# A change to a kernel

A Trainium2 kernel in Tile for eight cores. Each change is traced through the code before it is run; then its result is given, and at the end why.

## The inputs

From the reference program:

~~~python
D_MODEL = 1024
BATCH = 1
SEQ = 512
DEPTH = 2
HEAD_DIM = 64
N_SLOTS = 8
DILATED_GROUPS = ((128, 1), (512, 4), (2048, 16))
N_GROUPS = len(DILATED_GROUPS)
HALF_SPAN = 64
BLK = 64
ATT_WIDTH = N_SLOTS * HEAD_DIM
QKV_WIDTH = N_GROUPS * 3 * ATT_WIDTH
ALIBI_MAX = 8.0
POOL_WINDOWS = (2, 4, 8, 16)
POOL_GROUP = 128
POOL_WIDTH = len(POOL_WINDOWS) * POOL_GROUP
IN_WIDTH = QKV_WIDTH + POOL_WIDTH + 2 * D_MODEL
D_FF = -(-8 * D_MODEL // (3 * 256)) * 256
ALPHA = (2 * DEPTH) ** 0.25
BETA = (8 * DEPTH) ** -0.25
LN_EPS = 1e-5
N_MOD = 6
kernel_name = "hybrid_dilated_attn_pool_deepnorm_adaln"
_drawn_inputs = setup_float32
def setup_float32(seed: int = 0) -> dict:
    key = jax.random.key(0)
    ks = jax.random.split(key, 20)
    f32 = jnp.float32
    nrm = lambda k, shape, s: jax.random.normal(k, shape, f32) * s
    L = DEPTH
    return {
        "x": nrm(ks[0], (BATCH, SEQ, D_MODEL), 1.0),
        "c": nrm(ks[1], (BATCH, D_MODEL), 1.0),
        "w_ada": nrm(ks[2], (L, D_MODEL, N_MOD * D_MODEL), 0.2 * D_MODEL ** -0.5),
        "b_ada": nrm(ks[3], (L, N_MOD * D_MODEL), 0.01),
        "w_in": nrm(ks[4], (L, D_MODEL, IN_WIDTH), D_MODEL ** -0.5),
        "w_pool_mix": nrm(ks[5], (L, len(POOL_WINDOWS), POOL_GROUP, POOL_GROUP), POOL_GROUP ** -0.5),
        "pool_scale": 1.0 + nrm(ks[6], (L, POOL_WIDTH), 0.1),
        "w_att_out": nrm(ks[7], (L, ATT_WIDTH, D_MODEL), ATT_WIDTH ** -0.5),
        "w_pool_out": nrm(ks[8], (L, POOL_WIDTH, D_MODEL), POOL_WIDTH ** -0.5),
        "w_o": nrm(ks[9], (L, D_MODEL, D_MODEL), BETA * D_MODEL ** -0.5),
        "ln1_g": 1.0 + nrm(ks[10], (L, D_MODEL), 0.05),
        "ln1_b": nrm(ks[11], (L, D_MODEL), 0.02),
        "w_ffn_in": nrm(ks[12], (L, D_MODEL, 2 * D_FF), D_MODEL ** -0.5),
        "w_ffn_out": nrm(ks[13], (L, D_FF, D_MODEL), BETA * D_FF ** -0.5),
        "ln2_g": 1.0 + nrm(ks[14], (L, D_MODEL), 0.05),
        "ln2_b": nrm(ks[15], (L, D_MODEL), 0.02),
    }
def setup_float32(seed=0):
    import zlib
    import numpy as np
    out = dict(_drawn_inputs(seed))
    spreads = {}
    factors = {'b_ada': 6.908}
    for name, (base, spread) in spreads.items():
        noise = np.random.default_rng([zlib.crc32(name.encode()), seed]).standard_normal(out[name].shape)
        drawn = base * np.exp(spread * noise) if base else spread * noise
        out[name] = __import__('jax').numpy.asarray(drawn.astype(out[name].dtype))
    for name, factor in factors.items():
        out[name] = (out[name] * factor).astype(out[name].dtype)
    return out
def setup_inputs():
    return {k: jnp.asarray(v).astype(jnp.bfloat16) for k, v in setup_float32(0).items()}
~~~

## The kernel

This version passes the check below. Parts that the changes do not touch are left out, as marked.

~~~python
import contextlib
import itertools
import numpy as np
import ml_dtypes
import concourse.bass as bass
import concourse.tile as tile
from concourse import mybir
BF = mybir.dt.bfloat16
F32 = mybir.dt.float32
ALU = mybir.AluOpType
AF = mybir.ActivationFunctionType
AX = mybir.AxisListType
# ... lines 13 to 31 left out
def _tables():
# ... lines 33 to 61 left out
    for wi, w in enumerate(WINDOWS):
        big = np.zeros((512, 512), np.float64)
        for t in range(512):
            lo, hi = max(t - w // 2, 0), min(t + w // 2, 512)
# ... lines 66 to 75 left out
def kernel(tc, ins, outs):
# ... lines 77 to 83 left out
    eye_d = nc.inline_tensor(eye_np, name="eye")
    pid = nc.sync.partition_id()
    V, A, G, T = nc.vector, nc.scalar, nc.gpsimd, nc.tensor
    with contextlib.ExitStack() as stack:
# ... lines 88 to 91 left out
        rot = stack.enter_context(tc.sbuf_pool(name="rot", bufs=2))
        psp = stack.enter_context(tc.psum_pool(name="psp", bufs=8))
        def ps(name, shape=(128, 512), dt=F32):
            return psp.tile(list(shape), dt, name=name, tag="ps")
# ... lines 96 to 98 left out
        eye = cst.tile([128, 128], BF, name="eye")
        A.dma_start(out=eye[:], in_=eye_d[:, :])
        xin = act.tile([64, D], BF, name="xin")
        nc.sync.dma_start(out=xin[:], in_=ins["x"][0])
        def load_ada(l, ms):
            t = ada[l]
            for m in ms:
                nc.sync.dma_start(out=t[:, m * D : (m + 1) * D], in_=ins["w_ada"][l][:, m * D : (m + 1) * D])
# ... lines 107 to 118 left out
        QK = ((0, 0, 0), (64, 1, 0), (128, 0, 1), (192, 1, 1), (256, 2, 0), (320, 2, 1))
        def load_qk(l, which):
            v, qkv = w_in_view(l)
            if len(w_in) == l:
                w_in.append(wts.tile([128, 8, 896], BF, name=f"w_in{l}", tag="w_in"))
            t = w_in[l]
            for lo, g, j in which:
                nc.sync.dma_start(out=t[:, :, lo : lo + 64], in_=qkv[:, :, g, j, bass.ds(pid * 64, 64)])
# ... lines 127 to 158 left out
        def load_fi(l, i):
            if len(w_fi) == l:
                w_fi.append(wts.tile([128, 8, 2, 352], BF, name=f"w_fi{l}", tag="w_fi", bufs=1))
            v = ins["w_ffn_in"][l].rearrange("(k p) (a n) -> p k a n", p=128, a=2)
            for a in range(2):
                k = slice(4 * i, 4 * i + 4)
                nc.sync.dma_start(out=w_fi[l][:, k, a, :], in_=v[:, k, a, bass.ds(pid * 352, 352)])
        def load_fo(l):
            t = wts.tile([128, 3, D], BF, name=f"w_fo{l}", tag="w_fo", bufs=1)
            for i in range(3):
                n = 96 if i == 2 else 128
                nc.sync.dma_start(out=t[0:n, i, :], in_=ins["w_ffn_out"][l][128 * i : 128 * i + n])
            w_fo.append(t)
        ngate = [0]
        def dma_gate(src):
            t = cst.tile([1, 16], src.dtype, name=f"gate{ngate[0]}")
            ngate[0] += 1
            nc.sync.dma_start(out=t[:], in_=src)
# ... lines 177 to 204 left out
        A.activation(out=th[:], in_=ccol[:], func=AF.Tanh, scale=0.5)
        sc = cst.tile([128, 1], F32, name="sc")
        V.scalar_tensor_tensor(out=sc[:], in0=th[:], scalar=1.0, in1=ccol[:], op0=ALU.add, op1=ALU.mult)
        scb = cst.tile([128, 1], BF, name="scb")
        V.tensor_scalar(out=scb[:], in0=sc[:], scalar1=0.5, scalar2=None, op0=ALU.mult)
# ... lines 210 to 219 left out
        def mod_finish(l, lo, n, every):
            tot = cst.tile([128, 8 * n], F32, name=f"pmt{l}{lo}")
            V.tensor_reduce(out=tot[:], in_=every[:].rearrange("p r f -> p f r"), axis=AX.X, op=ALU.add)
            for m in range(lo, lo + n):
                one = 1.0 if m in (1, 2, 4, 5) else 0.0
                V.scalar_tensor_tensor(
                    out=mod[:, l, m, :], in0=tot[:, (m - lo) * 8 : (m - lo) * 8 + 8], scalar=one, in1=bada[:, l, m, :], op0=ALU.add, op1=ALU.add
                )
        kw = dict(skip_group_check=True)
        def warm(n):
            p = ps(f"warm{next(uid)}")
            for _ in range(n):
                T.matmul(p[:], eye[:], ones[:].unsqueeze(1).to_broadcast([128, 4, 128]), start=True, stop=True)
        class Exchange:
            def __init__(self, **dsts):
                self.dsts, self.names, self.inc = dsts, list(dsts), {}
                self.cm = tc.collective(replica_groups=GROUPS, shared_outs=[t[:] for t in dsts.values()], sems=len(dsts))
# ... lines 237 to 239 left out
            def send(self, name, src, **pattern):
                self.inc[name] = self.cc.remote_dma_broadcast_einops(self.dsts[name][:], src, remote_sem=self.sem(name), **pattern)
            def wait(self, name):
                self.cc.wait_inc(self.sem(name), self.inc.pop(name), acquire=[self.dsts[name][:]])
            def go(self, name, src, **pattern):
                self.send(name, src, **pattern)
# ... lines 246 to 249 left out
        def expand(name, col, tag, eng=G):
            t = cst.tile([128, 8, 32], BF, name=name, tag=tag, bufs=2)
            eng.tensor_copy(t[:], col.unsqueeze(2).to_broadcast([128, 8, 32]))
            return t
        class Prep:
            def __init__(self, name, i, g, b, s1=None, s0=None):
                self.i, self.double, self.name = i, s1 is not None, name
                if self.double:
                    gs = cst.tile([128, 8], F32, name=f"gs{i}")
                    G.tensor_tensor(out=gs[:], in0=g, in1=s1, op=ALU.mult)
                    self.ge = expand(f"ge{name}", gs[:], "ge")
                    G.tensor_copy(wcol[:, :, 0], gs[:])
                    G.tensor_tensor(out=wcol[:, :, 32], in0=bk[:, i, :], in1=s1, op=ALU.mult)
# ... lines 263 to 270 left out
            def rows(self):
                p = ps(f"rw_{self.name}", (128, 8, 128), BF)
                for k in range(8):
                    T.transpose(p[:, k, :], wcol[:, k, :], eye[:])
                t = self.rowst = cst.tile([128, 8, 128], BF, name=f"rows_{self.name}", tag="rowst", bufs=2)
                A.activation(out=t[:], in_=p[:], func=AF.Copy)
        class Boundary:
            def __init__(self, name, h, prep):
                self.name, self.h, self.p = name, h, prep
            def sums_pe(self, xres, rcv):
                yps = self.yps = ps(f"y_{self.name}", (128, 8, 32))
                T.matmul(yps[:], eye[:], xres[:], start=True, stop=False, **kw)
                for r in range(8):
                    T.matmul(yps[:], eye[:], rcv[:, r, :].rearrange("p (m t) -> p m t", m=8), start=False, stop=r == 7, **kw)
            def sums_act(self):
                self.y = rot.tile([128, 2, 8, 32], BF, name="ysq")
                A.activation(out=self.y[:, 0], in_=self.yps[:], func=AF.Copy)
                A.activation(out=self.y[:, 1], in_=self.yps[:], func=AF.Square)
            def sums_dve(self):
                self.yg = rot.tile([128, 8, 32], BF, name="yg")
                V.tensor_tensor(out=self.yg[:], in0=self.y[:, 0], in1=self.p.ge[:], op=ALU.mult)
# ... lines 292 to 295 left out
            def stats(self):
                y, sw = self.y, self.p.double and self.p.stat
                if self.p.double:
                    self.sb = ps(f"sb_{self.name}", (128, 3, 32))
                    for i in range(3):
                        for k in range(8):
                            T.matmul(self.sb[:, i, :], sw[:, i, k, :], y[:, 0, k, :], start=i + k == 0, stop=k == 7, **kw)
                st = self.st = ps(f"st_{self.name}", (128, 3, 32))
                for k in range(8):
                    T.matmul(st[:, 0:2, :], mean_w[:], y[:, :, k, :], start=k == 0, stop=k == 7, **kw)
                if self.p.double:
                    for k in range(8):
                        T.matmul(st[:, 2, :], sw[:, 3, k, :], y[:, 1, k, :], start=False, stop=k == 7, **kw)
            def small(self, n, dt=F32):
                return rot.tile([128, 32], dt, name=n)
            def chain_a(self, mid=None):
# ... lines 312 to 336 stand in the diff
                    mid()
                V.tensor_tensor(out=self.u[:], in0=sb[:, 1, :], in1=sq[:], op=ALU.mult)
                V.tensor_tensor(out=e1[:], in0=e1[:], in1=mp[:], op=ALU.subtract)
                V.tensor_tensor(out=self.u[:], in0=self.u[:], in1=e1[:], op=ALU.add)
            def chain_b(self):
                rb = self.rb = self.small("rb", BF)
                if self.p.double:
                    l2 = self.small("l2")
                    A.activation(out=l2[:], in_=self.u[:], func=AF.Ln)
                    self.r2 = self.small("r2", BF)
# ... lines 347 to 350 left out
                r = self.small("r")
# ... lines 352 to 354 left out
                V.scalar_tensor_tensor(out=mv[0:1, :], in0=self.st[0:1, 0, :], scalar=-1.0, in1=r[0:1, :], op0=ALU.mult, op1=ALU.mult)
                self.v = rot.tile([128, 8, 32], BF, name="v")
                V.tensor_tensor(out=self.v[:], in0=self.yg[:], in1=self.bc(self.rb), op=ALU.mult)
# ... lines 358 to 360 left out
            def bc(self, t):
                return t[:].unsqueeze(1).to_broadcast([128, 8, 32])
            def rows(self):
                q = self.q = ps(f"q_{self.name}", (128, 8, 32))
                for k in range(8):
                    T.matmul(q[:, k, :], self.p.rowst[:, k, :], mvs[self.h][:], start=True, stop=True)
            def output(self):
                q = self.q
                if not self.p.double:
                    o = rot.tile([128, 8, 32], BF, name="o")
                    V.tensor_tensor(out=o[:], in0=self.v[:], in1=q[:], op=ALU.add)
                    return o
                w = rot.tile([128, 8, 32], BF, name="w")
                V.tensor_tensor(out=w[:], in0=self.yg[:], in1=q[:], op=ALU.add)
                V.tensor_tensor(out=w[:], in0=w[:], in1=self.bc(self.r2), op=ALU.mult)
                h = rot.tile([128, 8, 32], BF, name="hown")
# ... lines 377 to 384 stand in the diff
                V.tensor_tensor(out=x[:], in0=cen[:], in1=self.p.ab[:], op=ALU.add)
                return x
        GATHER = dict(repeat="R p f -> S p R f")
        SCATTER = dict(rearrange="R p (S f) -> S p R f")
        def flat(t):
            return t[:].rearrange("p k t -> p (k t)")
        def h_tiles(name):
            return [act.tile([128, 8, 256], BF, name=f"hT{h}_{name}", tag=f"hT{h}", bufs=2) for h in range(2)]
        tx = ps("tx", (128, 8, 64), BF)
        for k in range(8):
            T.transpose(tx[:, k, :], xin[:, k * 128 : (k + 1) * 128], eye[0:64, 0:64])
        txv = tx[:].rearrange("p k (j f) -> p k f j", f=4)
        ey = act.tile([128, 8, 2, 64], BF, name="ey", tag="gts")
        A.activation(out=ey[:, :, 0, :].rearrange("p k (f j) -> p k f j", f=4), in_=txv, func=AF.Copy)
        A.preload_act_table_set(SET_LN)
        V.tensor_tensor(out=ey[:, :, 1, :], in0=ey[:, :, 0, :], in1=ey[:, :, 0, :], op=ALU.mult)
        pmm = mod_partial(0, 0, 2)
        dma_gate(pmm[0:1, 0:16])
        load_qk(0, QK[2:4])
        every0 = cst.tile([128, 8, 16], F32, name="every0")
        hT = h_tiles("l0")
        ex = Exchange(m=every0, h0=hT[0], h1=hT[1])
        ex.go("m", pmm[:], **GATHER)
        est = ps("est", (128, 2, 64))
        for k in range(8):
            T.matmul(est[:], mean_w[:], ey[:, k, :, :], start=k == 0, stop=k == 7)
        tA, tB = ps("tA", (128, 128), BF), ps("tB", (128, 128), BF)
        T.transpose(tA[:], rows[:, 0, :], eye[:])
        T.transpose(tB[:], rows[:, 1, :], eye[:])
        warm(12)
        emsq, ev, er = (cst.tile([128, 64], F32, name=n) for n in ("emsq", "ev", "er"))
        erb = cst.tile([128, 64], BF, name="erb")
        A.activation(out=emsq[:], in_=est[:, 0, :], func=AF.Square)
        V.scalar_tensor_tensor(out=ev[:], in0=est[:, 1, :], scalar=EPS, in1=emsq[:], op0=ALU.add, op1=ALU.subtract)
        A.activation(out=er[:], in_=ev[:], func=AF.Ln)
        A.activation(out=erb[:], in_=er[:], func=AF.Exp, scale=-0.5)
# ... lines 421 to 423 left out
        for h in range(2):
            t = slice(32 * h, 32 * h + 32)
            b832 = lambda a: a.unsqueeze(1).to_broadcast([128, 8, 32])
            ez = rot.tile([128, 8, 32], BF, name="w")
            V.tensor_tensor(out=ez[:], in0=ey[:, :, 0, t], in1=b832(est[:, 0, t]), op=ALU.subtract)
            if h == 0:
                mod_finish(0, 0, 2, every0)
            V.tensor_tensor(out=ez[:], in0=ez[:], in1=b832(erb[:, t]), op=ALU.mult)
            V.tensor_tensor(out=ez[:], in0=ez[:], in1=mod[:, 0, 1, :].unsqueeze(2).to_broadcast([128, 8, 32]), op=ALU.mult)
            hh = rot.tile([128, 8, 32], BF, name="hown")
            V.tensor_tensor(out=hh[:], in0=ez[:], in1=mod[:, 0, 0, :].unsqueeze(2).to_broadcast([128, 8, 32]), op=ALU.add)
            ex.send(f"h{h}", flat(hh), **GATHER)
        dma_gate(hh[0:1, 0, 0:16])
        load_qk(0, QK[4:6])
# ... lines 438 to 446 left out
        load_ada(0, (2, 3, 4, 5))
        load_mid(0, 1)
        for h in range(2):
            x = rot.tile([128, 8, 32], BF, name=f"xres{h}")
            V.tensor_scalar(out=x[:], in0=ey[:, :, 0, 32 * h : 32 * h + 32], scalar1=ALPHA, scalar2=None, op0=ALU.mult)
            xres.append(x)
        biasS = cst.tile([128, 1280], BF, name="biasS")
        biasT = cst.tile([128, 512], BF, name="biasT")
        def make_bias(i):
            for dst, src, n0 in (((biasS, tsd, 1024), (biasT, ttd, 256))[i],):
                for g, (a, b) in ((1, (n0, n0 + 128)), (2, (n0 + 128, n0 + 256)), (0, (0, n0))):
                    V.tensor_scalar(out=dst[:, a:b], in0=src[:, a:b], scalar1=slp[:, g : g + 1], scalar2=None, op0=ALU.mult)
        def gate_col(l, m):
            gc = cst.tile([128, 8], F32, name=f"gc{l}{m}")
            V.tensor_scalar(out=gc[:], in0=mod[:, l, m, :], scalar1=0.5, scalar2=None, op0=ALU.mult)
            return gc
        vo = [act.tile([128, 4, 128], BF, name=f"vo{g}") for g in range(3)]
# ... lines 464 to 471 left out
        V.tensor_tensor(out=prod[:, :, 2:5:2, :], in0=gb3, in1=gb3, op=ALU.mult)
        V.tensor_tensor(out=prod[:, :, 3, :], in0=gb3[:, :, 0, :], in1=gb3[:, :, 1, :], op=ALU.mult)
        psum5 = cst.tile([128, 15], F32, name="psum5")
        V.tensor_reduce(out=psum5[:], in_=prod[:].rearrange("p i j k -> p (i j) k"), axis=AX.X, op=ALU.add)
# ... lines 476 to 506 left out
        class Layer:
            def __init__(self, l):
                self.l = l
                self.kc = act.tile([64, 8, 4, 16], BF, name=f"kc{l}", tag="kc")
                self.vT0 = act.tile([128, 8, 4, 16], BF, name=f"vT0{l}", tag="vT0")
                self.vT1 = act.tile([128, 4, 8, 16], BF, name=f"vT1{l}", tag="vT1")
# ... lines 513 to 515 left out
            def inproj(self, h, b):
                self.evac(h, b, self.mm(h, b))
# ... lines 518 to 524 left out
            def evac(self, h, b, p):
# ... lines 526 to 533 left out
                elif b == 2:
                    A.activation(out=phase(qk2[0][64:128, 256 * h : 256 * h + 256]), in_=pv[0:64], func=AF.Copy)
                    V.tensor_copy(phase(qk2[1][64:128, 256 * h : 256 * h + 256]), pv[64:128])
                elif b == 3:
                    A.activation(out=self.vT0[:, :, f2, :], in_=pv, func=AF.Copy)
                elif b == 4:
                    A.activation(out=self.vT1[:, f2, :, :].rearrange("p e r j -> p r e j"), in_=pv, func=AF.Copy)
                else:
                    A.activation(out=self.gts[:, b - 5, 256 * h : 256 * h + 256], in_=p[:], func=AF.Tanh, scale=0.5)
            def maxima_b(self, half):
                q01, k01 = qk01
                q2, k2 = qk2
                if half == 0:
                    self.mx = rot.tile([128, 4], F32, name="mx")
                pB = ps(f"sB{self.l}{half}")
                for i in range(2):
                    n0, m0 = 16 + 128 * (2 * half + i), 128 * (2 * half + i)
                    T.matmul(pB[:, 256 * i : 256 * i + 128], q01[64:128, n0 : n0 + 128], k01[64:128, n0 : n0 + 128], start=True, stop=True)
                    T.matmul(pB[:, 256 * i + 128 : 256 * i + 256], q2[64:128, m0 : m0 + 128], k2[64:128, m0 : m0 + 128], start=True, stop=True)
                for i in range(2):
                    ph = 2 * half + i
                    junk = rot.tile([128, 256], BF, name="junk")
                    V.tensor_tensor_reduce(
                        out=junk[:], in0=pB[:, 256 * i : 256 * i + 256], in1=biasS[:, 1024:1280], scale=1.0,
                        scalar=-3e38, op0=ALU.add, op1=ALU.max, accum_out=self.mx[:, ph : ph + 1],
                    )
            def maxima_a(self, half):
                q01, k01 = qk01
                mx = self.mx
                pA = ps(f"sA{self.l}{half}")
                for i in range(2):
                    n0 = 16 + 128 * (2 * half + i)
                    for s in range(4):
                        T.matmul(
                            pA[32 * s : 32 * s + 32, 256 * i : 256 * i + 256],
                            q01[0:64, n0 + 32 * s : n0 + 32 * s + 32],
                            k01[0:64, 32 * s : 32 * s + 512].rearrange("d (p w) -> d p w", p=4)[:, :, 0:64],
                            start=True, stop=True,
                        )
                for i in range(2):
                    ph = 2 * half + i
                    junk = rot.tile([128, 256], BF, name="junk")
                    V.tensor_tensor_reduce(
                        out=junk[:], in0=pA[:, 256 * i : 256 * i + 256], in1=biasS[:, 256 * ph : 256 * ph + 256], scale=1.0,
                        scalar=mx[:, ph : ph + 1], op0=ALU.add, op1=ALU.max, accum_out=mx[:, ph : ph + 1],
                    )
                for i in range(2):
                    ph = 2 * half + i
                    V.tensor_scalar(
                        out=dms[ph][:, 16:144], in0=eye[:], scalar1=mx[:, ph : ph + 1], scalar2=-1.0, op0=ALU.mult, op1=ALU.mult
                    )
            def scores(self, half):
# ... lines 586 to 588 left out
                pA, pB = ps(f"tA{l}{half}"), ps(f"tB{l}{half}")
                phs = (2 * half, 2 * half + 1)
                for i, ph in enumerate(phs):
                    T.matmul(
                        pA[:, 256 * i : 256 * i + 256], eye[:], biasT[:, 64 * ph : 64 * ph + 64].unsqueeze(1).to_broadcast([128, 4, 64]),
                        start=i == 0, stop=False, **kw,
                    )
                T.matmul(
                    pB[:].rearrange("p (i n) -> p i n", i=2), eye[:], biasT[:, 256:512].unsqueeze(1).to_broadcast([128, 2, 256]),
                    start=True, stop=False, **kw,
                )
                for i, ph in enumerate(phs):
                    for c in range(4):
                        T.matmul(
                            pA[:, 256 * i + 64 * c : 256 * i + 64 * c + 64], ones[:], dms[ph][:, 32 * c : 32 * c + 64], start=False, stop=False, **kw
                        )
                    T.matmul(
# ... lines 606 to 608 left out
                for i, ph in enumerate(phs):
# ... lines 610 to 614 left out
                    for c in range(4):
                        T.matmul(
# ... lines 617 to 619 left out
                        if c % 2 == 0:
                            o, kx, qx = b[c // 2]
                            T.matmul(o, kx, qx, start=False, stop=True, **kw)
                self.pt = []
                for n, p in (("A", pA), ("B", pB)):
                    t = rot.tile([128, 512], BF, name=f"pt{n}")
# ... lines 626 to 645 stand in the diff
                for c in range(4):
                    v = (0, 1, 1, 2)[c]
                    T.matmul(pp[64:128, 128 * c : 128 * c + 128], u[:, c, :], poolm[:, 128 * v : 128 * v + 128], start=True, stop=True, **kw)
                    oc = pp[64:128, 128 * c : 128 * c + 128].rearrange("p (r f j) -> p r f j", r=2, f=4)
                    if c > 0:
                        T.matmul(oc[:, 0, :, 0:2], u[:, c - 1, :], poolm[:, 384:392], start=False, stop=True, **kw)
                    if c < 3:
                        T.matmul(oc[:, 1, :, 14:16], u[:, c + 1, :], poolm[:, 392:400], start=False, stop=True, **kw)
                A.activation(
                    out=self.ap[64:128].rearrange("p h r e j -> p h r (e j)"), in_=pp[64:128, :].rearrange("p (r h t) -> p h r t", r=8, h=2),
                    func=AF.Copy,
                )
            def values(self, half):
                l = self.l
                ptA, ptB = self.po[half]
                po, pz = ps(f"o{l}{half}", (128, 128)), ps(f"z{l}{half}", (128, 128))
                first = set()
                def mm(i, dst, lhs, cols, src):
                    key = (id(dst), i)
                    T.matmul(dst[64 * i : 64 * i + 64, cols], lhs, src, start=key not in first, stop=False, **kw)
                    first.add(key)
                for g in (1, 2):
                    for dst in (po, pz):
                        for i in range(2):
                            ph = 2 * half + i
                            lhs = vo[g][:, ph, 0:64] if dst is po else ones[:, 0:64]
                            mm(i, dst, lhs, slice(0, 128), ptB[:, 256 * i + 128 * (g - 1) : 256 * i + 128 * g])
                for c in range(4):
                    a, b = (16 if c == 0 else 0), (48 if c == 3 else 64)
                    for dst in (po, pz):
                        for i in range(2):
                            lhs = vo[0][:, c, 0:64] if dst is po else ones[:, 0:64]
                            mm(i, dst, lhs, slice(32 * c - 16 + a, 32 * c - 16 + b), ptA[:, 256 * i + 64 * c + a : 256 * i + 64 * c + b])
                rz = rot.tile([128, 128], F32, name="rz")
                V.reciprocal(rz[:], pz[:])
                for i in range(2):
                    s = slice(64 * i, 64 * i + 64)
                    V.tensor_tensor(
                        out=self.ap[0:64, half, :, i, :], in0=po[s, :].rearrange("p (r j) -> p r j", r=8),
                        in1=rz[s, :].rearrange("p (r j) -> p r j", r=8), op=ALU.mult,
                    )
            def pool_weights(self):
                l = self.l
                pmx = ps(f"pmx{l}", (128, 4, 128), BF)
                for g in range(4):
                    T.transpose(pmx[:, g, :], mix[l][:, g, :], eye[:])
                mixs = rot.tile([128, 4, 128], BF, name="mixs", bufs=1)
                V.tensor_tensor(
                    out=mixs[:], in0=pmx[:], in1=colB[:, 64 + 4 * l : 68 + 4 * l].unsqueeze(2).to_broadcast([128, 4, 128]), op=ALU.mult
                )
                self.mixs = mixs
            def pool_weights2(self):
                l = self.l
                for i in range(2):
                    p = ps(f"pw{l}{i}")
                    for r in range(4 * i, 4 * i + 4):
                        T.matmul(
                            p[64:128, 128 * (r % 4) : 128 * (r % 4) + 128], self.mixs[:, r // 2, 64 * (r % 2) : 64 * (r % 2) + 64],
                            wpo[l][:, r // 2, :], start=True, stop=True,
                        )
                    A.activation(out=wap[l][64:128, 4 * i : 4 * i + 4, :], in_=p[64:128, :].rearrange("p (r n) -> p r n", r=4), func=AF.Copy)
            def project(self, h, apR):
                l = self.l
                ya, yp = ps(f"ya{l}{h}", (128, 256)), ps(f"yp{l}{h}", (128, 256))
# ... lines 710 to 717 stand in the diff
                    )
                    uv.append(t)
# ... lines 720 to 746 stand in the diff
            return [act.tile([128, 8, 8, 32], BF, name=f"{name}{h}", tag=f"part{h}") for h in range(2)]
        def rcv_tiles(name):
            return [act.tile([128, 8, 256], BF, name=f"{name}{h}", tag=f"rcv{h}") for h in range(2)]
        def flat4(t):
            return t[:].rearrange("p s m t -> p (s m t)")
        def ffn_mm(l, h, i, a):
            n = 96 if i == 2 else 128
            hv = hT[h][:].rearrange("p r (k t) -> p r k t", k=8)
            p = ps(f"f{l}{h}{i}{a}", (128, 256))
            for k in range(8):
                T.matmul(p[0:n, :], w_fi[l][:, k, a, 128 * i : 128 * i + n], hv[:, :, k, :], start=k == 0, stop=k == 7)
            return p[0:n, :], n
        def ffn_a(pn):
            p, n = pn
            t = rot.tile([128, 256], BF, name="ft")
            A.activation(out=t[0:n, :], in_=p, func=AF.Tanh, scale=0.5)
            uu = rot.tile([128, 256], BF, name="fu")
            V.scalar_tensor_tensor(out=uu[0:n, :], in0=t[0:n, :], scalar=1.0, in1=p, op0=ALU.add, op1=ALU.mult)
            return uu
        def ffn_b(l, h, i, uu, pn, hid):
            p, n = pn
            hd = act.tile([128, 256], BF, name=f"hid{l}{h}{i}", tag=f"hid{h}{i}")
            V.tensor_tensor(out=hd[0:n, :], in0=uu[0:n, :], in1=p, op=ALU.mult)
            hid.append(hd)
        def ffn_tile(l, h, i, hid):
            uu = ffn_a(ffn_mm(l, h, i, 0))
            ffn_b(l, h, i, uu, ffn_mm(l, h, i, 1), hid)
        def ffn_terms(l, hid):
            def term(i):
                n = 96 if i == 2 else 128
                return (lambda m: w_fo[l][0:n, i, 128 * m : 128 * m + 128]), hid[i][0:n, :]
            return [term(i) for i in range(3)]
# ... lines 779 to 785 left out
        for l in range(L):
            lay = Layer(l)
            def open_a():
# ... lines 789 to 791 left out
                for h, t in enumerate(h_tiles(f"f{l}")):
# ... lines 793 to 797 left out
            if l == 0:
                lay.inproj(0, 0)
                ln_consts()
                make_stat(0)
                make_stat(1)
                for h, b in ((0, 1), (1, 0), (1, 1)):
                    lay.inproj(h, b)
                make_bias(0)
                lay.inproj(0, 2)
# ... lines 807 to 816 stand in the diff
                p01 = lay.mm(0, 1)
                pend.sums_pe(xres_old[1], ex.dsts["r1"])
                lay.evac(0, 1, p01)
                pend.sums_act()
                pend.sums_dve()
# ... lines 822 to 826 left out
                hh = pend.output()
                ex.send("h1", flat(hh), **GATHER)
                p04 = lay.mm(0, 4)
                lay.evac(0, 2, p02)
                lay.evac(0, 3, p03)
                A.preload_act_table_set(SET_EXP)
                lay.evac(0, 4, p04)
# ... lines 834 to 839 stand in the diff
                ex.wait("h1")
                ex.wait("m2")
                ex.close()
                mod_finish(1, 3, 3, ex.dsts["m2"])
                gcs = [gate_col(l, 2), gate_col(l, 5)]
                ex = open_a()
                make_stat(2)
                prep = Prep(f"1{l}", 2 * l, *bnds[2 * l], mod[:, l, 4, :], mod[:, l, 3, :])
                lay.inproj(1, 1)
# ... lines 849 to 875 stand in the diff
            ex.wait("ap0")
            wo_term = lambda m: w_o[l][:, 128 * m : 128 * m + 128]
            parts = part_tiles(f"pa{l}")
            if l == 0:
                ex.wait("m")
# ... lines 881 to 896 stand in the diff
            b0.sums_act()
            if l == 0:
                prep.rows()
                dma_gate(ex.dsts["r0"][0:1, 0, 0:16])
                load_fi(0, 1)
            b0.sums_dve()
            ex.wait("ap1")
            warm(1)
# ... lines 905 to 914 stand in the diff
            if l == 0:
                dma_gate(parts[1][0:1, 0, 6, 0:16])
# ... lines 917 to 922 stand in the diff
            hid = [[], []]
# ... lines 924 to 936 stand in the diff
            fo0 = partial_mm(f"fo{l}0", ffn_terms(l, hid[0]), 0, 2)
            b1.rows()
            hh = b1.output()
            ex.send("h1", flat(hh), **GATHER)
            partial_evac(fo0, parts[0], gcs[1])
            if l == 0:
                pmm = mod_partial(1, 0, 3)
                ex.send("m1", pmm[:], **GATHER)
                ex.wait("h1")
                ex.wait("m1")
                every1 = ex.dsts["m1"]
# ... lines 948 to 955 left out
                    tiles[f"h{h}"] = hN[h]
            else:
                fall = {}
                for h in range(2):
                    for i in range(2):
# ... lines 961 to 971 stand in the diff
                prep = Prep("20", 1, *bnds[1], mod[:, 1, 1, :], mod[:, 1, 0, :])
            else:
                prep = Prep("21", 3, lnv[:, 2, 1, :], lnv[:, 3, 1, :])
            uu = ffn_a(ffn_mm(l, 1, 0, 0))
            xres = [bds[0].residual()]
            ffn_b(l, 1, 0, uu, ffn_mm(l, 1, 0, 1), hid[1])
            prep.rows()
            uu = ffn_a(ffn_mm(l, 1, 1, 0))
            xres.append(bds[1].residual())
            ffn_b(l, 1, 1, uu, ffn_mm(l, 1, 1, 1), hid[1])
            ex.wait("r0")
# ... lines 983 to 988 stand in the diff
            bds[0].sums_act()
            uu = ffn_a(ffn_mm(l, 1, 2, 0))
            bds[0].sums_dve()
            A.preload_act_table_set(SET_LN)
            bds[0].stats()
            fb2 = ffn_mm(l, 1, 2, 1)
            last_hid = lambda: ffn_b(l, 1, 2, uu, fb2, hid[1])
# ... lines 996 to 1002 left out
            hh = bds[0].output()
            if l == 0:
                ex.send("h0", flat(hh), **GATHER)
            partial(f"fo{l}1", ffn_terms(l, hid[1]), parts[1], gcs[1])
            ex.send("r1", flat4(parts[1]), **SCATTER)
            xres_old = xres
            if l == 0:
                ex.wait("h0")
                ex.wait("r1")
                dma_gate(ex.dsts["r1"][0:1, 0, 0:16])
                load_mix(1)
# ... lines 1014 to 1020 stand in the diff
        ov = out[0].rearrange("(r j f) d -> j f r d", r=8, f=4)
        def finish(h, o):
            for i in range(2):
                fin = act.tile([32, 512], BF, name=f"fin{h}{i}", tag=f"hT{h}", bufs=2)
# ... lines 1025 to 1031 stand in the diff
                ex.send(f"o{h}{i}", fin[:], **GATHER)
        def store(h):
            for i in range(2):
                ex.wait(f"o{h}{i}")
                for e, eng in enumerate((nc.sync, nc.scalar)):
                    eng.dma_start(out=ov[:, 2 * h + e, :, 512 * i : 512 * i + 512], in_=fall[f"o{h}{i}"][16 * e : 16 * e + 16])
        finish(0, hh)
        warm(4)
        ex.wait("r1")
        bds[1].sums(xres_old[1], ex.dsts["r1"])
        store(0)
        warm(2)
        bds[1].stats()
        bds[1].chain()
# ... lines 1046 to 1052 stand in the diff
~~~

## The check

Each version is built for the chip and then run in the instruction-level simulator with its race detector on. The run must end, and the outputs must be finite and agree with the reference within bounds. A version can fail by a data race, a semaphore race, a deadlock, NaN or inf, wrong values, a read of memory that it has not written, or a refusal by the build. The simulator fills memory that was never written with NaN and refuses most reads of bytes that still belong to an earlier tile. Tile gives a tile its slot at its first write; tiles of one tag take their slots in the order in which the code first writes them, while other ready work may be reordered; a deadlock over slots is found when the kernel is built.

## Change 1, to the kernel above

~~~diff
--- before.py
+++ after.py
@@ -312,25 +312,27 @@
                 st, mv = self.st, mvs[self.h]
                 msq, v1 = self.small("msq"), self.small("v1")
                 l1 = self.l1 = self.small("l1")
-                A.activation(out=msq[:], in_=st[:, 0, :], func=AF.Square)
+                mb = self.mb = self.small("mb")
                 if not self.p.double:
+                    V.tensor_copy(mb[:], st[:, 0, :])
+                    V.tensor_tensor(out=msq[:], in0=mb[:], in1=mb[:], op=ALU.mult)
                     V.scalar_tensor_tensor(out=v1[:], in0=st[:, 1, :], scalar=EPS, in1=msq[:], op0=ALU.add, op1=ALU.subtract)
                     A.activation(out=l1[:], in_=v1[:], func=AF.Ln)
                     return
                 sb = self.sb
                 mp, c2, e1, sq = (self.small(n) for n in ("mp", "c2", "e1", "sq"))
                 self.u = self.small("u1")
-                self.mb = self.small("mb", BF)
                 V.tensor_copy(c2[:], sb[:, 0, :])
                 V.tensor_scalar(out=mv[64:65, :], in0=sb[64:65, 0, :], scalar1=-1.0, scalar2=None, op0=ALU.mult)
+                V.tensor_copy(mb[:], st[:, 0, :])
                 V.tensor_tensor(out=c2[:], in0=sb[:, 0, :], in1=c2[:], op=ALU.mult)
-                V.tensor_copy(self.mb[:], st[:, 0, :])
+                V.tensor_tensor(out=msq[:], in0=mb[:], in1=mb[:], op=ALU.mult)
+                V.tensor_tensor(out=mp[:], in0=sb[:, 2, :], in1=mb[:], op=ALU.mult)
                 V.scalar_tensor_tensor(out=v1[:], in0=st[:, 1, :], scalar=EPS, in1=msq[:], op0=ALU.add, op1=ALU.subtract)
                 A.activation(out=l1[:], in_=v1[:], func=AF.Ln)
                 A.activation(out=sq[:], in_=l1[:], func=AF.Exp, scale=0.5)
                 A.activation(out=mv[32:33, :], in_=l1[32:33, :], func=AF.Exp, scale=0.5)
                 V.tensor_scalar(out=mv[0:1, :], in0=st[0:1, 0, :], scalar1=-1.0, scalar2=None, op0=ALU.mult)
-                V.tensor_tensor(out=mp[:], in0=sb[:, 2, :], in1=self.mb[:], op=ALU.mult)
                 V.scalar_tensor_tensor(out=e1[:], in0=v1[:], scalar=self.p.c4, in1=st[:, 2, :], op0=ALU.mult, op1=ALU.add)
                 V.tensor_tensor(out=mp[:], in0=mp[:], in1=c2[:], op=ALU.add)
                 if mid is not None:
@@ -377,8 +379,10 @@
                 V.tensor_tensor(out=h[:], in0=w[:], in1=self.p.sh[:], op=ALU.add)
                 return h
             def residual(self):
+                mb = self.small("mbb", BF)
+                V.tensor_copy(mb[:], self.mb[:])
                 cen = rot.tile([128, 8, 32], BF, name="cen")
-                V.tensor_tensor(out=cen[:], in0=self.y[:, 0], in1=self.bc(self.mb), op=ALU.subtract)
+                V.tensor_tensor(out=cen[:], in0=self.y[:, 0], in1=self.bc(mb), op=ALU.subtract)
                 V.tensor_tensor(out=cen[:], in0=cen[:], in1=self.bc(self.rb), op=ALU.mult)
                 V.tensor_tensor(out=cen[:], in0=cen[:], in1=self.p.ag[:], op=ALU.mult)
                 x = rot.tile([128, 8, 32], BF, name=f"xres{self.h}")
@@ -626,20 +630,20 @@
                     A.activation(out=t[:], in_=p[:], func=AF.Exp, scale=0.125)
                     self.pt.append(t)
                 self.po[half] = self.pt
-            def transposes(self):
+            def transposes(self, i):
                 l = self.l
-                self.u = rot.tile([128, 4, 64], BF, name="u", bufs=1)
-                for i, src in enumerate((self.vT0, self.vT1)):
-                    tv = ps(f"tv{l}{i}", (128, 4, 128), BF)
-                    for c in range(4):
-                        t = src[:, 2 * c : 2 * c + 2] if i == 0 else src[:, c : c + 1]
-                        T.transpose(tv[:, c, :], t.rearrange("p a b j -> p (a b j)"), eye[:])
-                    if i == 0:
-                        A.activation(out=self.u[:], in_=tv[:, :, 64:128], func=AF.Copy)
-                        A.activation(out=vo[0][:, :, 0:64], in_=tv[:, :, 0:64], func=AF.Copy)
-                    else:
-                        A.activation(out=vo[1][:, :, 0:64], in_=tv[:, :, 0:64], func=AF.Copy)
-                        A.activation(out=vo[2][:, :, 0:64], in_=tv[:, :, 64:128], func=AF.Copy)
+                src = (self.vT0, self.vT1)[i]
+                tv = ps(f"tv{l}{i}", (128, 4, 128), BF)
+                for c in range(4):
+                    t = src[:, 2 * c : 2 * c + 2] if i == 0 else src[:, c : c + 1]
+                    T.transpose(tv[:, c, :], t.rearrange("p a b j -> p (a b j)"), eye[:])
+                if i == 0:
+                    self.u = rot.tile([128, 4, 64], BF, name="u", bufs=1)
+                    A.activation(out=self.u[:], in_=tv[:, :, 64:128], func=AF.Copy)
+                    A.activation(out=vo[0][:, :, 0:64], in_=tv[:, :, 0:64], func=AF.Copy)
+                else:
+                    A.activation(out=vo[1][:, :, 0:64], in_=tv[:, :, 0:64], func=AF.Copy)
+                    A.activation(out=vo[2][:, :, 0:64], in_=tv[:, :, 64:128], func=AF.Copy)
             def pooling(self):
                 pp = ps(f"pp{self.l}")
                 u = self.u
@@ -710,8 +714,10 @@
                 for r in range(8):
                     T.matmul(ya[:], wap[l][0:64, r, :], apR[0:64, r, :], start=r == 0, stop=r == 7)
                     T.matmul(yp[:], wap[l][64:128, r, :], apR[64:128, r, :], start=r == 0, stop=r == 7)
+                return ya, yp
+            def merge(self, h, y2):
                 uv = []
-                for a, y in enumerate((ya, yp)):
+                for a, y in enumerate(y2):
                     t = rot.tile([128, 256], BF, name=f"uv{a}")
                     V.scalar_tensor_tensor(
                         out=t[:], in0=self.gts[:, a, 256 * h : 256 * h + 256], scalar=1.0, in1=y[:], op0=ALU.add, op1=ALU.mult
@@ -720,27 +726,26 @@
                 merged = rot.tile([128, 256], BF, name="merged")
                 V.tensor_tensor(out=merged[:], in0=uv[0][:], in1=uv[1][:], op=ALU.add)
                 return merged
-        def partial_mm(name, terms, lo=0, hi=4):
+        BANKS = (((0, 1), "v"), ((2, 3), "a"), ((4, 5), "v"), ((6,), "a"), ((7,), "v"))
+        def partial_mm(name, terms, lo=0, hi=5):
             res = []
             for i in range(lo, hi):
                 p = ps(f"{name}{i}")
-                for j in range(2):
-                    m = 2 * i + j
+                for j, m in enumerate(BANKS[i][0]):
                     for n, (lhs, rhs) in enumerate(terms):
                         T.matmul(p[:, 256 * j : 256 * j + 256], lhs(m), rhs, start=n == 0, stop=n == len(terms) - 1)
                 res.append((i, p))
             return res
         def partial_evac(res, part, gc):
             for i, p in res:
-                for j in range(2):
-                    m = 2 * i + j
+                for j, m in enumerate(BANKS[i][0]):
                     dst = part[:, :, m, :]
                     src = p[:, 256 * j : 256 * j + 256].rearrange("p (s t) -> p s t", s=8)
-                    if i % 2 == 1:
+                    if BANKS[i][1] == "a":
                         A.activation(out=dst, in_=src, func=AF.Identity, scale=gc[:, m : m + 1])
                     else:
                         V.tensor_scalar(out=dst, in0=src, scalar1=gc[:, m : m + 1], scalar2=None, op0=ALU.mult)
-        def partial(name, terms, part, gc, lo=0, hi=4):
+        def partial(name, terms, part, gc, lo=0, hi=5):
             for i in range(lo, hi):
                 partial_evac(partial_mm(name, terms, i, i + 1), part, gc)
         def part_tiles(name):
@@ -807,10 +812,9 @@
                 lay.inproj(1, 2)
                 lay.maxima_b(0)
                 lay.maxima_a(0)
-                for b in (3, 4):
-                    lay.inproj(0, b)
-                    lay.inproj(1, b)
+                lay.inproj(0, 3)
                 make_bias(1)
+                lay.inproj(1, 3)
                 ex = open_a()
             else:
                 lay.inproj(0, 0)
@@ -834,6 +838,8 @@
                 pmm = mod_partial(1, 3, 3)
                 ex.send("m2", pmm[:], **GATHER)
                 lay.inproj(0, 5)
+                dma_gate(hT[1][0:1, 0, 0:16])
+                load_fi(1, 1)
                 xres.append(pend.residual())
                 lay.maxima_b(0)
                 lay.inproj(0, 6)
@@ -849,27 +855,31 @@
                 lay.inproj(1, 2)
                 lay.maxima_a(0)
                 lay.inproj(1, 3)
-                lay.inproj(1, 4)
-            lay.transposes()
+            lay.transposes(0)
             lay.scores(0)
+            if l == 0:
+                lay.inproj(0, 4)
+            lay.inproj(1, 4)
+            lay.transposes(1)
             lay.pooling()
             lay.pool_weights()
-            lay.inproj(0, 5) if l == 0 else lay.inproj(1, 0)
             lay.values(0)
             ex.send("ap0", lay.ap[:, 0].rearrange("p r e j -> p (r e j)"), **GATHER)
-            lay.maxima_b(1)
-            if l == 0:
+            dma_gate(lay.ap[0:1, 0, 0, 0, :])
+            if l == 0:
+                load_fi(0, 0)
+                lay.maxima_b(1)
+                lay.maxima_a(1)
+                lay.inproj(0, 5)
+                lay.inproj(0, 6)
+                lay.pool_weights2()
                 pmm = mod_partial(0, 2, 4)
                 ex.send("m", pmm[:], **GATHER)
+            else:
+                load_fo(1)
+                lay.inproj(1, 0)
+                lay.maxima_b(1)
                 lay.maxima_a(1)
-                lay.inproj(0, 6)
-                lay.pool_weights2()
-                dma_gate(lay.ap[0:1, 0, 0, 0, :])
-                load_fi(0, 0)
-            else:
-                lay.maxima_a(1)
-                dma_gate(lay.ap[0:1, 0, 0, 0, :])
-                load_fo(1)
                 lay.inproj(1, 5)
                 lay.pool_weights2()
                 prep.rows()
@@ -881,16 +891,16 @@
                 mod_finish(0, 2, 4, ex.dsts["m"])
                 gcs = [gate_col(l, 2), gate_col(l, 5)]
                 prep = Prep(f"1{l}", 2 * l, *bnds[2 * l], mod[:, l, 4, :], mod[:, l, 3, :])
-            mg = [lay.project(0, ex.dsts["ap0"])]
-            lay.inproj(1, 5 if l == 0 else 6)
+            mg = [lay.merge(0, lay.project(0, ex.dsts["ap0"]))]
+            lay.scores(1)
             partial(f"wo{l}0", [(wo_term, mg[0][:])], parts[0], gcs[0])
             ex.send("r0", flat4(parts[0]), **SCATTER)
-            lay.scores(1)
+            lay.inproj(1, 5 if l == 0 else 6)
+            lay.values(1)
+            ex.send("ap1", lay.ap[:, 1].rearrange("p r e j -> p (r e j)"), **GATHER)
             if l == 0:
                 lay.inproj(1, 6)
             A.preload_act_table_set(SET_LN)
-            lay.values(1)
-            ex.send("ap1", lay.ap[:, 1].rearrange("p r e j -> p (r e j)"), **GATHER)
             b0, b1 = bds = [Boundary(f"1{l}{h}", h, prep) for h in range(2)]
             ex.wait("r0")
             b0.sums_pe(xres[0], ex.dsts["r0"])
@@ -905,10 +915,11 @@
             b0.stats()
             b0.chain()
             A.preload_act_table_set(SET_EXP)
-            mg.append(lay.project(1, ex.dsts["ap1"]))
+            y2 = lay.project(1, ex.dsts["ap1"])
             b0.rows()
             hh = b0.output()
             ex.send("h0", flat(hh), **GATHER)
+            mg.append(lay.merge(1, y2))
             warm(3)
             partial(f"wo{l}1", [(wo_term, mg[1][:])], parts[1], gcs[0])
             ex.send("r1", flat4(parts[1]), **SCATTER)
@@ -917,6 +928,7 @@
                 load_fo(0)
                 ada.append(wts.tile([128, 6 * D], BF, name="ada1", tag="ada", bufs=1))
                 load_ada(1, range(3))
+                load_qk(1, QK)
             warm(4)
             ex.wait("h0")
             hT = [ex.dsts["h0"], ex.dsts["h1"]]
@@ -924,13 +936,13 @@
             ffn_tile(l, 0, 0, hid[0])
             ffn_tile(l, 0, 1, hid[0])
             ex.wait("r1")
+            uu = ffn_a(ffn_mm(l, 0, 2, 0))
             b1.sums_pe(xres[1], ex.dsts["r1"])
             b1.sums_act()
             b1.sums_dve()
-            uu = ffn_a(ffn_mm(l, 0, 2, 0))
             A.preload_act_table_set(SET_LN)
+            ffn_b(l, 0, 2, uu, ffn_mm(l, 0, 2, 1), hid[0])
             b1.stats()
-            ffn_b(l, 0, 2, uu, ffn_mm(l, 0, 2, 1), hid[0])
             b1.chain()
             A.preload_act_table_set(SET_EXP)
             parts = part_tiles(f"pf{l}")
@@ -961,11 +973,7 @@
                         pool, tag = ((wts, "w_in"), (cst, "stat"))[i]
                         fall[f"o{h}{i}"] = tiles[f"o{h}{i}"] = pool.tile([32, 8, 512], BF, name=f"fall{h}{i}", tag=tag, bufs=2)
             ex = Exchange(**tiles)
-            if l == 0:
-                dma_gate(hT[1][0:1, 0, 0:16])
-                load_ada(1, range(3, 6))
-                load_qk(1, QK)
-            partial(f"fo{l}0", ffn_terms(l, hid[0]), parts[0], gcs[1], 2, 4)
+            partial(f"fo{l}0", ffn_terms(l, hid[0]), parts[0], gcs[1], 2, 5)
             ex.send("r0", flat4(parts[0]), **SCATTER)
             if l == 0:
                 mod_finish(1, 0, 3, every1)
@@ -983,6 +991,7 @@
             if l == 0:
                 dma_gate(ex.dsts["r0"][0:1, 0, 0:16])
                 load_v(1)
+                load_ada(1, range(3, 6))
                 load_gates(1)
             bds = [Boundary(f"2{l}{h}", h, prep) for h in range(2)]
             bds[0].sums_pe(xres[0], ex.dsts["r0"])
@@ -1014,7 +1023,6 @@
                 load_mid(1, 0)
                 load_mid(1, 1)
                 load_fi(1, 0)
-                load_fi(1, 1)
                 hT = hN
                 xres = [bds[0].residual()]
                 pend = bds[1]
@@ -1025,7 +1033,7 @@
                 to = ps(f"to{h}{i}", (32, 512), BF)
                 for k in range(4):
                     T.transpose(to[:, 128 * k : 128 * k + 128], o[:, 4 * i + k, :], eye[:])
-                if i == 0:
+                if i == 1:
                     A.activation(out=fin[:], in_=to[:], func=AF.Copy)
                 else:
                     V.tensor_copy(fin[:], to[:])
@@ -1046,7 +1054,7 @@
         warm(3)
         bds[1].rows()
         hh = bds[1].output()
-        warm(2)
+        warm(1)
         finish(1, hh)
         store(1)
         ex.close()
~~~

### Trace

1. Diff in order.
 - `chain_a`: `mb` becomes an F32 tile of `rot`, made for single and double boundaries. `msq` becomes a Vector product of `mb` instead of an ACT Square of PSUM, and `mp` is computed earlier.
 - `residual`: new BF tile `mbb`, cast from `self.mb`.
 - `transposes(i)`: one source per call; `u` is created when i == 0.
 - `project` is split into `project` (PSUM `ya`, `yp`) and `merge` (tags `uv0`, `uv1`, `merged`).
 - `BANKS`: five PSUM tiles instead of four; the evacuating engine comes from the table.
 - Layer starts: `inproj` order for b = 3, 4; in layer 1 a new `dma_gate(hT[1][0:1, 0, 0:16])` and `load_fi(1, 1)`.
 - Middle: order of scores, transposes, values, maxima, weight loads; `scores(1)` comes before the wo partial.
 - `load_qk(1, QK)` is earlier, `load_ada(1, range(3, 6))` later, and one old gate is removed. `ffn_a` and `ffn_b` shift around `b1`.
 - End: `fin` engines swapped, `warm(1)`.

2. `chain_a`. Writer of `mb`: `V.tensor_copy(mb[:], st[:, 0, :])`, in both branches before the product that reads it. `mp` takes `sb[:, 2, :]` from PSUM and `mb` from SBUF. The Trainium skill's PSUM page allows a VectorE instruction one tensor input from PSUM, so the operand count is legal. `msq` has two SBUF inputs starting at partition 0, so the quadrants are equal. `mp` is next used by `mp += c2`, and `c2` is already a product by then. `mb` is per-boundary: with two `rot` slots, `b0` and `b1` each hold one until their `residual()` reads it. Is a third `mb` written before a release that comes later in code? In layer 0, `bds[0].residual()` is coded before `pend.chain...` of layer 1 and `pend.residual()` before `b0` of layer 1, so each release precedes the reuse. The single boundaries of layer 1 come after `xres.append(bds[1].residual())`. Closed.

3. `transposes`. Index 0 needs `vT0` halves 0 and 1. Layer 0 runs `inproj(0, 3)` and `inproj(1, 3)`; layer 1 has `p03` evacuated and `inproj(1, 3)`. Index 1 needs b = 4: layer 0 runs `inproj(0, 4)` then `inproj(1, 4)`; layer 1 has `p04` and `inproj(1, 4)`. `u` is written at index 0 and read in `pooling`, after both calls. `vo` is read only in `values(0)`, later. Closed.

4. `project`/`merge`. `merge(0)` reads `gts` columns 0:256 for b = 5, 6. Layer 0 evacuates both before the `ap0` wait; layer 1 does so at its start. `merge(1)` needs `inproj(1, 5)` and `inproj(1, 6)`, both coded before `y2`. Does holding `ya`, `yp` over `b0.rows()` and `output()` exhaust eight PSUM slots? After `b0.chain()` the tiles with readers still to come are `ya`, `yp` and the new `q`; `sb` and `st` are read only up to the chain. At most five or so are live. `merge` does not need a tile coded after it. Closed.

5. `BANKS`. Indices 0..4 give m = 0,1 / 2,3 / 4,5 / 6 / 7: all eight once. `partial_mm(..., 0, 2)` gives 0..3 and `partial(..., 2, 5)` gives 4..7. The evacuation loops the same tuples, so every `part[:, :, m, :]` is written before its send. The one-entry banks use only columns 0:256 and read only those.

6. Reordered middle. `scores(1)` needs `dms[2:4]` from `maxima_a(1)`; in layer 0 that runs after `values(0)`, in layer 1 after `inproj(1, 0)` and `maxima_b(1)`, both before `scores(1)`. `pt` has two generations, and `values(0)` is coded before `scores(1)`. `make_bias(1)` still precedes `scores(0)`. The gate on `lay.ap[0:1, 0, 0, 0, :]` follows `values(0)`, which writes that partition and half. Closed.

7. Weight loads. `load_fi(1, 1)` finds `len(w_fi) == 2`, because `load_fi(1, 0)` at the end of layer 0 appended the tile; it fills k = 4..7, first read by `ffn_mm(1, ...)`. `load_qk(1, QK)` makes `w_in1` by its own `len(w_in) == l` test; `load_v(1)` still follows it. `load_ada(1, range(3, 6))` is read by `mod_partial(1, 3, 3)` in layer 1, coded later. Weights are sound.

8. The new gate. `dma_gate(hT[1][0:1, 0, 0:16])` does `nc.sync.dma_start(out=t[:], in_=src)`, a read of partition 0, slot R = 0 of `hT[1]`. Which tile is that? The end of layer 0 sets `hT = hN`, and `tiles[f"h{h}"] = hN[h]` made `hN[1]` the `h1` destination of the exchange still open. In layer 1 its data leaves each core by `ex.send("h1", flat(hh), **GATHER)`; slot R = 0 comes from core 0. Has the receipt been acknowledged at the gate? Code order in layer 1: send `h1`, evacs, send `m2`, `inproj(0, 5)`, the new gate, `load_fi(1, 1)`, `pend.residual()`, `maxima_b(0)`, `inproj(0, 6)`, and only then `ex.wait("h1")`.

9. Could a left-out line wait earlier? `wait` does `self.inc.pop(name)`, so a second wait after one send would fail on the missing key; the printed wait is therefore the one belonging to this send. Do neighbours protect the gate? The matmuls on `hT` between send and wait, `lay.mm(0, ...)` and `inproj(0, ...)`, use half 0, whose `ex.wait("h0")` stands at the end of layer 0. The gates on `ex.dsts["r0"]` and `ex.dsts["r1"]` all follow their waits. The deleted gate in layer 0 read the earlier `hT[1]` after its `ex.wait("h1")`. The new one stands on the other side.

10. What orders the read with the write? On cores other than 0 the bytes are written by core 0's DMA, and the only signal of their landing is `self.sem("h1")`, waited later with `acquire=[self.dsts[name][:]]`. The Trainium skill's DMA page says data has landed only once the completion count has arrived, and that placing DMAs on one queue does not order them. A local dependency, even on this core's own send, cannot order core 0's send. The gate can run before, during or after the arrival. The bytes may also be unfilled when read, but the missing order holds on every schedule.

11. `ffn` shift around `b1`: `uu` and its second matmul stay paired and `hid[0]` gets its third entry before `fo0`. `fin` engine swap and `warm` counts touch no new bytes.

12. Weighing: steps 2 to 7 and 11 close. Steps 8 to 10 leave a DMA read of a tile under remote write, ahead of the only wait for it. The expected report is a data race between the gate and core 0's write into `hN[1]`; the nearest alternative is a refusal because those bytes have not been written for this tile yet.

Verdict before the run: it fails with a data race (chance of passing: 8 in 100).

### Result

The version failed with a data race.

~~~text
concourse.bass_interp.WorkerRaceCondition: Worker process crashed during simulation: 1 (exit code 1), 2 (exit code 1), 3 (exit code 1), 4 (exit code 1), 5 (exit code 1), 6 (exit code 1), 7 (exit code 1), 8 (exit code 1)
Worker 1 raised bass_rust.RaceCondition: Multi-core race on hT1_l1_1281: prior op issued by core 0, current op issued by core 0 (detected on core 0)
READ(hT1_l1_1281) without proper synchronization with prior op WRITE(hT1_l1_1281) that updates collective_7_88 to 18, but this READ only waited on collective_7_88 >= 16. The current op is SDMA packets on HWDGE queue of SP (qSPDynamicHW) engines 0,1,2,3,4,5,6,7,8,9,10,11,12,13,14,15 (#71 on engine 0).
Prior Instruction I-1747 :  PL RemoteDMABroadcastHostgenTriggerAnt wait:S[DVE_88]>=215 out=[dt.bfloat16@hT1_l1_1281_set:[[2048, 128], [1, 2048]]] in=[dt.bfloat16@hown_1745_set:[[256, 128], [1, 256]]] contiguous_bytes=512 remote_sem=108 remote_sem_name=collective_7_88 local_sem_update=SyncUpdate(sync_type='semaphore', id=130, ant_name='DMAHOSTGEN1_88', update_mode='sem-add-imm', update_value=16, update_reg=None) src_stride_d=0 src_stride_i=262144 src_stride_j=0 dst_stride_s=512 dst_stride_i=262144 dst_stride_j=0 dim_i=128 dim_j=1 dst_shared=False cce=0 cce_dtype=0 replica_group_size=8 port_peer [cut]
Current Instruction I-1801 :  SP DMACopy wait:S[DMAHW0_88]>=144 out=[dt.bfloat16@gate7_1800_set:[[16, 1], [1, 16], [1, 1]]] in=[dt.bfloat16@hT1_l1_1281_set:[[2048, 1], [1, 16], [1, 1]]] queue=qSPDynamicHW mode=Copy oob_is_err=True cce_op=AluOpType.bypass single_packet=False ant_dge_precooked=False  update:S[DMAHW0_88]+=16 layer=timed_kernel
Prior Instruction Traceback:
File "kernel.py", line 832, in kernel
ex.send("h1", flat(hh), **GATHER)
File "kernel.py", line 241, in send
self.inc[name] = self.cc.remote_dma_broadcast_einops(self.dsts[name][:], src, remote_sem=self.sem(name), **pattern)
~~~

## Trying a fix

Steps 8 to 10 found it: I-1801, the DMA into `gate7`, reads `hT1_l1_1281` although only `collective_7_88` >= 16 is waited for; the `h1` broadcast I-1747 first takes that semaphore to 18. Both are core 0's. The gate must follow `ex.wait("h1")`, with `load_fi(1, 1)` behind it.

~~~diff
--- before.py
+++ after.py
@@ -839,10 +839,10 @@
                 ex.send("m2", pmm[:], **GATHER)
                 lay.inproj(0, 5)
-                dma_gate(hT[1][0:1, 0, 0:16])
-                load_fi(1, 1)
                 xres.append(pend.residual())
                 lay.maxima_b(0)
                 lay.inproj(0, 6)
                 ex.wait("h1")
+                dma_gate(hT[1][0:1, 0, 0:16])
+                load_fi(1, 1)
                 ex.wait("m2")
                 ex.close()
~~~

The gate becomes a later read of a buffer that `ex.wait("h1")` acquires, so it waits for the full count of the broadcast. `load_fi(1, 1)` still precedes every layer 1 `ffn_mm`. The `h1` send needs nothing that the sync queue issues after the gate, so no circular wait appears, and no tile or slot is added. What remains is a fault in the later part of layer 1, which the failing run never reached; the trace closes those steps. Chance of passing: 88 in 100.

The patched version passed the check.

The pass bears out the cause and, by running on past the gate, shows no further fault in the rest of layer 1; the patched version was not run on a chip. The patch cures the race: the read waits for the full count. It gives up the early start of `load_fi(1, 1)` ahead of the `h1` wait, but keeps it gated in layer 1. "No tile or slot is added" holds, since both lines only move.

## Why change 1 failed

By the settled rule from the tools' source, `wait_inc` here only declares a count, and of the accesses to its `acquire=` buffers only later ones wait for it. A gate coded earlier is therefore tied to nothing that marks the arrival.

Before the change, `load_fi(1, 1)` stood at the end of layer 0, behind a gate on `ex.dsts["r1"]` that followed `ex.wait("r1")`.

No printed line reads the gate tile, and the copy only delays `load_fi(1, 1)`. On a chip the copy could fetch old or new bytes that no printed line uses, so only the checker objects.

The trace in hindsight. Steps 8 to 10 decided it. They identified the right tile, and step 12 the writer, core 0's push into `hN[1]`; the message shows core 0 also colliding on its own copy. One clause is false: step 3 says that `vo` is read only in `values(0)`, but `values(1)` reads it too, also after both `transposes` calls, so its conclusion stands. Step 8 leans on left-out lines for the creation of `hN`; the name `hT1_l1_1281` in the message confirms the destination. The refusal that step 12 kept as an alternative was not what the simulator met first; in the patched version the read comes after the wait.

To carry over. When a change adds or moves a read of an exchange's destination, by a gate DMA or by any other instruction, check that the read follows, in code, the wait that acquires that buffer. A gate that must come earlier can read a locally produced tile instead.
